# A change to a kernel

A Trainium2 kernel in Tile. Each change is traced through the code before it is run; then its result is given, and at the end why.

## The inputs

From the reference program:

~~~python
D_MODEL = 1024
BATCH = 1
SEQ = 256
DEPTH = 2
D_FF = 2816
HEAD_DIM = 64
N_Q_HEADS = 16
N_KV_HEADS = 2
Q_PER_KV = N_Q_HEADS // N_KV_HEADS
ATTN_WIDTH = N_Q_HEADS * HEAD_DIM
KV_WIDTH = N_KV_HEADS * HEAD_DIM
WINDOW = 128
ATTN_BLOCK = 128
SGU_CHUNK = 128
SGU_GROUPS = 8
SGU_GROUP_CH = 128
SGU_WIDTH = SGU_GROUPS * SGU_GROUP_CH
IN_SPLIT_SIZES = (ATTN_WIDTH, KV_WIDTH, KV_WIDTH, SGU_WIDTH, SGU_WIDTH, D_MODEL, D_MODEL)
IN_WIDTH = sum(IN_SPLIT_SIZES)
IN_SPLIT_POINTS = tuple(int(p) for p in np.cumsum(IN_SPLIT_SIZES)[:-1])
RMS_EPS = 1e-6
LN_EPS = 1e-5
MASK_VALUE = -1e30
N_MEM = 256
MIX_WIDTH = D_MODEL
N_GROUPS = 4
GROUP_WIDTH = MIX_WIDTH // N_GROUPS
CONF_WIDTH = 31
HG_HEADS = 4
HG_DK = GROUP_WIDTH // HG_HEADS
HG_DV = GROUP_WIDTH // HG_HEADS
HG_CHUNK = 64
SC_WIDTH = 3
MLA_HEADS = 4
MLA_NOPE = 64
MLA_ROPE = 32
MLA_V = GROUP_WIDTH // MLA_HEADS
MLA_Q_LORA = 256
MLA_KV_LORA = 128
ROPE_BASE = 10000.0
Q_BLOCK = 128
XA_HEADS = 4
XA_HEAD_DIM = 64
def setup_inputs(seed=0):
    out = dict(first_inputs(seed))
    for name, value in second_inputs(seed + 1).items():
        if name != "x":
            out[name + "_2"] = value
    return out
def setup_inputs(seed=0):
    import zlib
    import numpy as np
    out = dict(_drawn_inputs(seed))
    spreads = {}
    factors = {'attn_sinks': 3.644,
     'sgu_ln_g': 2.894,
     'sgu_ln_b': 7.043,
     'g_mix_2': 4.994,
     'a_dw_b_2': 8.0,
     'a_ln_g_2': 8.0,
     'a_ln_b_2': 8.0,
     'h_onorm_g_2': 8.0,
     'c_dw_b_2': 8.0,
     'm_qa_g_2': 8.0,
     'm_kva_g_2': 8.0,
     'm_qn_g_2': 8.0,
     'm_kn_g_2': 8.0,
     'g_branch_2': 8.0,
     'g_xq_2': 8.0,
     'g_mem_2': 8.0,
     'x_qn_g_2': 8.0,
     'x_kn_g_2': 8.0,
     'g_ffn_2': 8.0}
    for name, (base, spread) in spreads.items():
        noise = np.random.default_rng([zlib.crc32(name.encode()), seed]).standard_normal(out[name].shape)
        drawn = base * np.exp(spread * noise) if base else spread * noise
        out[name] = __import__('jax').numpy.asarray(drawn.astype(out[name].dtype))
    for name, factor in factors.items():
        out[name] = (out[name] * factor).astype(out[name].dtype)
    return out
~~~

## The kernel

This version passes the check below. Parts that the changes do not touch are left out, as marked.

~~~python
from contextlib import ExitStack
import numpy as np
import concourse.bass as bass
import concourse.tile as tile
from concourse import mybir
F32 = mybir.dt.float32
F32R = mybir.dt.float32r
I32 = mybir.dt.int32
U8 = mybir.dt.uint8
AF = mybir.ActivationFunctionType
ALU = mybir.AluOpType
AX = mybir.AxisListType
P = 128
DEPTH = 2
ADD, SUB, MUL, MAX = ALU.add, ALU.subtract, ALU.mult, ALU.max
# ... lines 16 to 21 left out
def _consts():
    i = np.arange(P)
    ident = np.eye(P, dtype=np.float32)
# ... lines 25 to 27 left out
    ones = np.ones((P, P), np.float32)
    c00 = (np.eye(P) - 1.0 / 256).astype(np.float32)
    c01 = np.full((P, P), -1.0 / 256, np.float32)
    sel = np.zeros((P, 16), np.float32)
# ... lines 32 to 38 left out
    sel[64:, 6] = np.tile(inv, 4)
# ... lines 40 to 57 left out
SW = np.concatenate([np.arange(16, 32), np.arange(16)])
AH = np.concatenate([np.concatenate([np.arange(64) + 64 * c, np.arange(64) + 64 * (8 + c)]) for c in range(8)])
def layout(**inp):
    A = {k: np.asarray(v) for k, v in inp.items()}
    D = {}
# ... lines 63 to 96 left out
    pv = []
    for l in range(DEPTH):
# ... lines 99 to 103 left out
        D[f"xwkv_{l}"] = np.stack(_tiles(A["x_wkv_2"][l], [hk, hk + 64], 8))
        D[f"xwo_{l}"] = np.concatenate(_tiles(A["x_wo_2"][l], c4, 2), axis=1)
        D[f"fw1_{l}"] = np.stack(_tiles(A["f_w13_2"][l], ff, 8))
        D[f"fw2_{l}"] = np.stack(_tiles(A["f_w2_2"][l], c4, 22))
        e = lambda n: A[n + "_2"][l]
        rope = lambda g: np.concatenate([g, g[64 + SW]])
        taps = lambda w: np.concatenate([w[:, :P].T, w[:, P:].T], axis=1)
        pv.append(np.concatenate([_cols(v) for v in (
            e("g_mix"), e("a_ln_g"), e("a_ln_b"), e("a_dw_b"), e("h_onorm_g"), e("c_dw_b"), e("m_qa_g"), e("m_kva_g"),
# ... lines 113 to 118 stand in the diff
    def __init__(self, tc, ctx, I, out, dbg=None):
        self.tc, self.nc, self.I, self.O, self.dbg = tc, tc.nc, I, out, dbg
        nc = tc.nc
        self.V, self.S, self.G, self.T = nc.vector, nc.scalar, nc.gpsimd, nc.tensor
        pool = lambda n, b, **k: ctx.enter_context(tc.tile_pool(name=n, bufs=b, **k))
        self.cp = pool("const", 1)
        self.wr = pool("wraw", 3)
        self.wh = pool("whi", 4)
        self.wl = pool("wlo", 4)
        self.u2 = pool("u2", 26)
# ... lines 129 to 135 stand in the diff
        return self.u2.tile(list(shape), dt, tag="u2", name="u2")
    def quad(self, dt=F32, shape=(P, 4, 256)):
        return self.u4.tile(list(shape), dt, tag="u4", name="u4")
    def tmp(self, shape=(P, 512)):
        return self.tp.tile(list(shape), F32, tag="t", name="t")
    def aux(self, shape):
        return self.ax.tile(list(shape), F32, tag="ax", name="ax")
    def sm(self, n, tag):
        return self.sp.tile([P, n], F32, tag=tag, name=tag)
    def consts(self):
        nc, I = self.nc, self.I
        cf = self.cp.tile([P, 6 * P + 16], F32, name="cf")
        nc.sync.dma_start(out=cf, in_=I["cf"][:, :6 * P + 16])
        self.ident, self.s_le_t, self.cmask, self.ones, self.c00, self.c01 = (
            cf[:, i * P:(i + 1) * P] for i in range(6))
        self.sel = lambda i, n=1: cf[:, 6 * P + i:6 * P + i + n]
# ... lines 152 to 160 left out
        pv = self.cp.tile([P, DEPTH * NPV1], F32, name="pv1")
# ... lines 162 to 171 left out
    def pvec(self, l, name, c, half=False):
        o = l * NPV1 + PV1[name] + c
        return (self.hp1 if half else self.pv1)[:, o:o + 1]
    def wload(self, src, n):
        raw = self.wr.tile([P, 2048], F32, tag="wr", name="wr")
        self.nc.sync.dma_start(out=raw[:, :n], in_=src)
        parts = []
        for o in range(0, n, 1024):
            m = min(1024, n - o)
            hi = self.wh.tile([P, 1024], F32R, tag="wh", name="wh")
# ... lines 182 to 191 left out
    def mm3(self, out, a, b, start, stop):
        T = self.T
        T.matmul(out, a[0], b[0], start=start, stop=False, skip_group_check=True)
        T.matmul(out, a[0], b[1], start=False, stop=False, skip_group_check=True)
        T.matmul(out, a[1], b[0], start=False, stop=stop, skip_group_check=True)
    def gemm(self, srcs, ks, x, width=256):
        ps = self.mm.tile([P, width // P, 256], F32, tag="mm", name="mm")
        nk = ks[-1][1]
        for src, (k0, k1) in zip(srcs, ks):
            w = self.wload(src, (k1 - k0) * width)
            for k in range(k0, k1):
                for m in range(width // P):
                    self.mm3(ps[:, m, :], w((k - k0) * width + m * P, P), x(k), k == 0 and m == 0, k == nk - 1)
        return ps
    def gemm_tok(self, src, nk, x, width=256):
        ps = self.mm.tile([P, 2, width], F32, tag="mm", name="mm")
        w = self.wload(src, nk * width)
        for k in range(nk):
            for b in range(2):
                xb = tuple(a[:, b * P:(b + 1) * P] for a in x(k))
                self.mm3(ps[:, b, :], xb, w(k * width, width), k == 0 and b == 0, k == nk - 1)
        return ps
    def split(self, src, g=None, dst=None):
        u = dst() if dst else self.unit(F32R, (P, 2, 256))
        hi, lo = u[:, 0, :], u[:, 1, :]
        if g is None:
            self.S.copy(hi, src)
            self.V.tensor_tensor(lo, src, hi.bitcast(F32), SUB)
        else:
            self.S.activation(hi, src, AF.Copy, scale=g)
            self.V.scalar_tensor_tensor(lo, src, g, hi.bitcast(F32), MUL, SUB)
        return hi, lo
    def pairs(self):
        free = []
        def get():
            if not free:
                t = self.quad(F32R, (P, 2, 2, 256))
# ... lines 229 to 238 stand in the diff
            if n <= 2:
                for i in range(n):
                    c = slice(i, i + 1)
                    V.scalar_tensor_tensor(out[:, c], q[:, c], u[:, c], q[:, c], MUL, MUL)
            else:
                V.tensor_tensor(out, q, u, MUL)
                V.tensor_tensor(out, out, q, MUL)
        vsq(h, z, v, False)
        V.scalar_tensor_tensor(h, h, -10.0 / 3, h, ADD, MUL)
        V.scalar_tensor_tensor(z, h, 5.0, z, ADD, MUL)
        vsq(h, z, w, True)
        V.scalar_tensor_tensor(y, h, 0.5625, z, ADD, MUL)
        return y
    def ssq_tok(self, sqs):
        ps = self.aux([P, 2])
        for i, q in enumerate(sqs):
            for b in range(2):
                self.T.matmul(ps[:, b:b + 1], q[:, b * P:(b + 1) * P], self.ones[:, 0:1],
                              start=i == 0 and b == 0, stop=i == len(sqs) - 1, skip_group_check=True)
        return ps
    def rowb(self, r):
        ps = self.aux([P, 256])
# ... lines 261 to 263 left out
    def rowb_sb(self, r):
        ps = self.rowb(r)
        t = self.rp.tile([P, 256], F32, tag="rb", name="rb")
        self.S.copy(t, ps)
        return t
    def add_sq(self, a, sq):
        if a is None:
            return sq
        t = self.tmp()
        self.G.tensor_tensor(t, a, sq, ADD)
        return t
    def fold(self, a):
        t = self.tmp((P, 256))
        self.G.tensor_tensor(t, a[:, :256], a[:, 256:], ADD)
        return t
    def square(self, src):
# ... lines 280 to 296 stand in the diff
        rb = self.rowb(r)
        old, self.xs = self.xs, [None] * 4
        def update(c):
            j, h = divmod(c, 2)
            if h == 0:
                self.xs[j] = self.unit(F32, (P, 2, 256))
            t = self.tmp((P, 256))
            self.V.scalar_tensor_tensor(t, ys[j][:, h, :], gcol(c), rb, MUL, MUL)
            self.G.tensor_tensor(self.xs[j][:, h, :], old[j][:, h, :], t, ADD)
        return update
    def y_evac(self, ps):
        y = self.unit(F32, (P, 2, 256))
        sq = self.square(ps)
        self.V.tensor_copy(y, ps)
        return y, sq
    def scale_evac(self, ps, rb):
        t = self.tmp((P, 2, 256))
        self.V.tensor_tensor(t, ps, rb[:, None, :].to_broadcast([P, 2, 256]), MUL)
        return t
    def ffn(self, w1, w2, x, rb):
        acts, room = [], self.pairs()
        for j in range(22):
            ps = self.gemm([w1[j]], [(0, 8)], x)
            t = self.scale_evac(ps, rb)
            s = self.tmp((P, 256))
            self.S.activation(s, t[:, 0, :], AF.Silu)
            p = self.tmp((P, 256))
            self.G.tensor_tensor(p, s, t[:, 1, :], MUL)
            acts.append(self.split(p, dst=room))
        for m in range(4):
            ks = [(0, 8), (8, 16), (16, 22)]
# ... lines 328 to 337 stand in the diff
        for h in range(2):
            k = slice(h * 64, h * 64 + 64)
            pa = self.aux([P, 3, P])
            T.matmul(pa[:, 0, :], qc[k, 0:P], kT[k, 0:P], start=True, stop=True)
            T.matmul(pa[:, 1:3, :], qc[k, P:256], kT[k, :], start=True, stop=True)
            V.tensor_tensor(s[:, h, :], pa[:, 0, :], self.cmask, ADD)
            S.copy(s[:, 2 + h, :], pa[:, 1, :])
            V.copy_predicated(s[:, 2 + h, :], self.cm, pa[:, 2, :])
        o = l * 32 + c * 4
        m, nm, den, es = self.sm(4, "am"), self.sm(4, "an"), self.sm(4, "ad"), self.sm(4, "ae")
# ... lines 348 to 351 left out
        for i in range(4):
            S.activation(p[:, i, :], s[:, i, :], AF.Exp, bias=nm[:, i:i + 1], scale=0.125,
                         accum_out=den[:, i:i + 1])
# ... lines 355 to 360 left out
        pt = self.aux([P, 4, P])
        for i in range(4):
            T.transpose(pt[:, i, :], p[:, i, :], self.ident)
        t = self.ap_.tile([P, 3, 2, P], F32, tag="pt", name="pt")
# ... lines 365 to 367 left out
        po = self.aux([P, 256])
        for h in range(2):
            k = slice(h * 64, h * 64 + 64)
            T.matmul(po[k, 0:P], vb[:, 0, k], t[:, 0, h, :], start=True, stop=True)
            T.matmul(po[k, P:256], vb[:, 1, k], t[:, 1, h, :], start=True, stop=False)
            T.matmul(po[k, P:256], vb[:, 0, k], t[:, 2, h, :], start=False, stop=True)
        return self.split(po, dst=room)
    def mix1(self, l):
        V, S, T, G, I = self.V, self.S, self.T, self.G, self.I
        wt, bs = self.quad(F32, (P, 8, P)), self.quad(F32, (P, 8, P))
# ... lines 378 to 384 stand in the diff
        for j in range(4):
            ps = self.gemm([win[j]], K8, x)
            u = self.unit(F32, (P, 2, 256))
            V.tensor_tensor(u, ps, rb[:, None, :].to_broadcast([P, 2, 256]), MUL)
            q += [u[:, 0, :], u[:, 1, :]]
        ps = self.gemm([win[4]], K8, x)
        kv = self.unit(F32, (P, 2, 256))
        V.tensor_tensor(kv, ps, rb[:, None, :].to_broadcast([P, 2, 256]), MUL)
        pv = self.aux([P, 2, P])
        for b in range(2):
            T.transpose(pv[:, b, :], kv[:, 1, b * P:(b + 1) * P], self.ident)
        vb = self.ap_.tile([P, 2, P], F32, tag="vb", name="vb", bufs=1)
# ... lines 397 to 404 left out
        gates, ya, room = [], [], self.pairs()
# ... lines 406 to 413 left out
        for j in range(4):
            ps = self.gemm_tok(win[13 + j], 8, x)
            for b in range(2):
                S.activation(vg[b][j // 2][:, (j % 2) * 256:(j % 2) * 256 + 256], ps[:, b, :], AF.Gelu,
                             scale=r[:, b:b + 1])
        for b in range(2):
            st = self.sm(12, "st")
# ... lines 421 to 424 left out
            rs = self.rstd(mv[:, 1:2], 1, 1.0, 1e-5)
# ... lines 426 to 451 left out
        mg, room = [], self.pairs()
        half = self.cp_half
# ... lines 454 to 461 left out
        ev = [self.y_evac(self.gemm([I[f"wo_{l}"][j]], K8, lambda k: mg[k])) for j in range(4)]
        self.update = self.post_norm([e[0] for e in ev], [e[1] for e in ev], lambda c: self.pvec(l, "mp", c))
    def p2(self, l, name, c=0, n=1):
        o = l * NPV2 + PV2[name] + c
        return self.pv2[:, o:o + n]
    def rope_tables(self):
        V = self.V
        R = slice(64, 128)
# ... lines 470 to 486 left out
        t = self.cp.tile([P, 256], F32, name="rope")
        self.S.activation(t[R], a[R], AF.Sin)
        V.tensor_scalar(t[R], t[R], self.sel(8)[R], None, MUL)
        self.rope = t
    def lower_bounds(self):
        V = self.V
# ... lines 493 to 497 left out
        self.S.activation(e0, e0, AF.Exp)
        self.S.activation(e1, e1, AF.Exp)
        V.tensor_tensor(e0, e0, e1, ADD)
        V.reciprocal(e0, e0)
        V.tensor_tensor(e1, e1, e0, MUL)
        t = self.cp.tile([P, 12], F32, name="lb")
        V.tensor_scalar(t[:, 0:4], e1, 0.5, 0.5, MUL, ADD)
# ... lines 505 to 584 stand in the diff
            t = self.tmp((P, 256))
            self.V.scalar_tensor_tensor(t, y[:, c, :], self.p2(l, "gb", 2 * i + c), rb, MUL, MUL)
            out.append(self.split(t))
        return out
    def hgrn(self, l, qs, th, v):
        V, S, T, G = self.V, self.S, self.T, self.G
        u = lambda: self.unit(F32, (P, 2, 256))
# ... lines 592 to 628 left out
        tok = lambda a, n: slice(a, a + n)
        row = lambda h: slice(h * 64, h * 64 + 64)
        acc = self.hp.tile([P, 2, 4, 32], F32, tag="acc", name="acc")
        def small(i, km, qm):
# ... lines 633 to 649 left out
        diag = [self.unit(F32, (P, 4, P)) for h in range(2)]
        off = [self.unit(F32, (P, 2, 2, P)) for h in range(2)]
# ... lines 652 to 654 left out
        for m in (32, 64):
            step(m // 2)
            for h in range(2):
                ps = self.aux([P, 4, m])
                for i in range(P // m):
                    p0, t0 = i * m, (i ^ 1) * m
                    kt, qt = (kb, qb) if i & 1 else (kf, qf)
                    for c in range(2):
                        for b in range(2):
                            T.matmul(ps[p0:p0 + m, c * 2 + b, :], kt[row(h), c, tok(b * P + p0, m)],
                                     qt[row(h), c, tok(b * P + t0, m)], start=True, stop=True)
                for i in range(P // m):
                    p0, t0 = i * m, (i ^ 1) * m
                    S.copy(diag[h][p0:p0 + m, :, t0:t0 + m], ps[p0:p0 + m])
        step(64)
        for h in range(2):
            ps = self.aux([P, 2, 2, P])
            for c in range(2):
# ... lines 673 to 686 stand in the diff
            a = self.mp.tile([P, 256], F32, tag=f"cv{n}{c}", name="cv")
            self.V.tensor_scalar(a, h[:, c, 0:256], w(c * n), b(c), MUL, ADD)
            for k in range(1, n):
                if False:
                    t = self.tp.tile([P, 256], F32, tag="cvp", name="cvp", bufs=3)
                    self.S.activation(t, h[:, c, k:k + 256], AF.Copy, scale=w(c * n + k))
                    self.G.tensor_tensor(a, a, t, ADD)
                else:
# ... lines 695 to 730 stand in the diff
        g = lambda j: self.gemm([w[j]], [(0, 8)], x)
        cat = [None] * 4
        f2 = lambda t: t.rearrange("p a b -> p (a b)")
        rbc = rb[:, None, :].to_broadcast([P, 2, 256])
        ha = self.unit(F32, (P, 2, 256))
        V.tensor_tensor(ha, g(0), rbc, MUL)
        t = self.scale_evac(g(1), rb)
        S.activation(t, t, AF.Tanh, scale=0.5)
        hpad = self.mp.tile([P, 2, 286], F32, tag="hpad", name="hpad")
        G.memset(hpad[:, :, 0:15], 0.0)
# ... lines 741 to 747 stand in the diff
            h = self.unit(F32, (P, 2, 256))
            S.activation(h, t, AF.Tanh, scale=0.5)
            th.append(h)
        qps = g(6)
        qsb = self.unit(F32, (P, 2, 256))
        S.copy(f2(qsb), f2(qps))
        ps = self.gemm_tok(w[7], 8, x)
# ... lines 755 to 763 stand in the diff
        cpad = self.mp.tile([P, 2, 258], F32, tag="cpad", name="cpad")
        G.memset(cpad[:, :, 0:1], 0.0)
        G.memset(cpad[:, :, 257:258], 0.0)
        G.tensor_tensor(cpad[:, :, 1:257], t, rbc, MUL)
# ... lines 768 to 791 stand in the diff
            T.matmul(pc[:, c, :], self.c00, ca[c], start=True, stop=False)
            T.matmul(pc[:, c, :], self.c01, ca[1 - c], start=False, stop=True)
        sq = self.square(pc)
        xc = self.tmp((P, 2, 256))
        V.tensor_copy(xc, pc)
        ra = self.rstd(self.ssq_tok([sq[:, 0:256], sq[:, 256:512]]), 2, 1.0 / 256, 1e-6)
        rba = self.rowb(ra)
        ya = self.unit(F32, (P, 2, 256))
        for c in range(2):
            t = self.tmp((P, 256))
            V.scalar_tensor_tensor(t, xc[:, c, :], self.p2(l, "alg", c), rba, MUL, MUL)
            V.tensor_scalar(t, t, self.p2(l, "alb", c), None, ADD)
# ... lines 804 to 815 stand in the diff
        xq = [self.split(cq[:, c, :], self.p2(l, "qa", c)) for c in range(2)]
        sqk = self.square(ck)
        xk = [self.split(ck[:, 0, :], self.p2(l, "kva"))]
        R, R2, H = slice(64, 96), slice(96, 128), slice(64, 128)
        krr = self.unit(F32, (P, 2, 256))
        V.scalar_tensor_tensor(krr[H, 0, :], ck[H, 1, :], self.p2(l, "kn")[H], self.rope[H], MUL, MUL)
        V.tensor_copy(krr[R, 1, :], krr[R2, 0, :])
        V.tensor_tensor(krr[R, 1, :], krr[R, 0, :], krr[R, 1, :], ADD)
        V.tensor_copy(krr[R2, 1, :], krr[R, 1, :])
        st = self.aux([P, 8])
        for b in range(2):
            t = slice(b * P, b * P + P)
            t2 = slice(256 + b * P, 256 + b * P + P)
# ... lines 829 to 843 stand in the diff
            qps = self.aux([P, 2, 256])
# ... lines 845 to 851 stand in the diff
            for h in range(2):
                self.mm3(kps[:, h, :], wk((2 * c + h) * P, P), xk[0], h == 0, True)
            S.copy(f2(kh[0:64, 2 * c:2 * c + 2, :]), f2(kps[0:64]))
            S.activation(f2(skh[:, 2 * c:2 * c + 2, :]), f2(kps), AF.Square)
        pv = self.aux([P, 2, 256])
        for b in range(2):
# ... lines 858 to 866 stand in the diff
            for h in range(4):
# ... lines 868 to 906 stand in the diff
            xn = self.unit(F32, (P, 2, 256))
            self.V.tensor_tensor(xn, ps, self.xs[j], ADD)
            new.append(xn)
# ... lines 910 to 925 stand in the diff
            ps = self.mm.tile([P, 2, 256], F32, tag="mm", name="mm")
            for k in range(2):
                for m in range(2):
                    self.mm3(ps[:, m, :], w(j * 512 + k * 256 + m * P, P), o[k], k == 0 and m == 0, k == 1)
# ... lines 930 to 936 stand in the diff
        hf = self.cp.tile([P, 1], F32, name="half")
        self.V.memset(hf, 0.5)
# ... lines 939 to 944 stand in the diff
            self.xs.append(u)
        self.rope_tables()
        self.lower_bounds()
        if stop != 10:
            with self.tc.tile_pool(name="attn", bufs=2) as self.ap_:
                for l in range(DEPTH):
# ... lines 951 to 953 left out
                    if stop == l:
                        for c in range(8):
                            self.update(c)
# ... lines 957 to 962 stand in the diff
                    self.ffn2(l)
        for j in range(4):
            self.nc.sync.dma_start(out=self.O[:, j * 512:(j + 1) * 512],
                                   in_=self.xs[j].rearrange("p a b -> p (a b)"))
def kernel(**inputs):
# ... lines 968 to 971 left out
    I = {k: nc.dram_tensor(k, a.shape, mybir.dt.from_np(a.dtype), kind="ExternalInput").ap() for k, a in arrays.items()}
# ... lines 973 to 978 left out
~~~

## The check

Each version is built for the chip and then run in the instruction-level simulator with its race detector on. The run must end, and the outputs must be finite and agree with the reference within bounds. A version can fail by a data race, a semaphore race, a deadlock, NaN or inf, wrong values, a read of memory that it has not written, or a refusal by the build. The simulator fills memory that was never written with NaN and refuses most reads of bytes that still belong to an earlier tile. Tile gives a tile its slot at its first write; tiles of one tag take their slots in the order in which the code first writes them, while other ready work may be reordered; a deadlock over slots is found when the kernel is built.

## Change 1, to the kernel above

~~~diff
--- before.py
+++ after.py
@@ -113,6 +113,7 @@
             e("g_branch"), e("g_xq"), e("g_mem"), e("g_ffn"), np.tile(e("x_qn_g"), 2), np.tile(e("x_kn_g"), 2),
             rope(e("m_qn_g")), rope(e("m_kn_g")), np.concatenate([e("m_kn_g")[:64], np.ones(64, np.float32)]))] + [taps(e("a_dw_w")), taps(e("c_dw_w"))]
             + [_cols(A["h_gamma_2"][:, d].reshape(-1)) for d in range(2)], axis=1))
+    D["onorm"] = A["h_onorm_g_2"]
     D["pv2"] = np.ascontiguousarray(np.concatenate(pv, axis=1))
     return D
 class Net:
@@ -129,7 +130,7 @@
         self.u4 = pool("u4", 11)
         self.tp = pool("tmp", 5)
         self.rp = pool("rowb", 4)
-        self.sp = pool("small", 4)
+        self.sp = pool("small", 3)
         self.mm = pool("psmm", 3, space=bass.MemoryType.PSUM)
         self.ax = pool("psax", 5, space=bass.MemoryType.PSUM)
     def unit(self, dt=F32, shape=(P, 512)):
@@ -229,10 +230,13 @@
                 free.extend([t[:, 0], t[:, 1]])
             return free.pop(0)
         return get
-    def rstd(self, src, n, scale, eps):
+    def rstd(self, src, n, scale=None, eps=None):
         V = self.V
-        v, w, z, h, y = (self.sm(n, f"{t}{n}") for t in "vwzhy")
-        V.tensor_scalar(v, src, scale, eps, MUL, ADD)
+        w, z, h, y = (self.sm(n, f"{t}{n}") for t in "wzhy")
+        v = src
+        if scale is not None:
+            v = self.sm(n, f"v{n}")
+            V.tensor_scalar(v, src, scale, eps, MUL, ADD)
         V.tensor_scalar(z.bitcast(I32), v.bitcast(I32), -0.5, float(0x5F3759DF), MUL, ADD)
         V.tensor_scalar(w, v, -27.0 / 1024, None, MUL)
         def vsq(out, q, u, last):
@@ -280,17 +284,25 @@
         sq = self.tmp()
         self.S.activation(sq, src.rearrange("p a b -> p (a b)"), AF.Square)
         return sq
+    def sum_sq(self):
+        a = None
+        for j in range(4):
+            a = self.add_sq(a, self.square(self.xs[j]))
+        return self.ssq_tok([self.fold(a)])
+    def eps_of(self, st):
+        e = self.sm(2, "eD")
+        self.V.tensor_scalar(e, st, 1e-6 / 1024, 1e-12, MUL, ADD)
+        return e
     def pre_norm(self, gcol, update=None):
-        x, a = [], None
+        x = []
         for j in range(4):
             for c in (2 * j, 2 * j + 1):
                 if update:
                     update(c)
                 x.append(self.split(self.xs[j][:, c % 2, :], gcol(c)))
-        for j in range(4):
-            a = self.add_sq(a, self.square(self.xs[j]))
-        r = self.rstd(self.ssq_tok([self.fold(a)]), 2, 1.0 / 1024, 1e-6)
-        return (lambda k: x[k]), r, self.rowb_sb(r)
+        st = self.sum_sq()
+        r = self.rstd(st, 2, 1.0 / 1024, 1e-6)
+        return (lambda k: x[k]), r, self.rowb_sb(r), st
     def post_norm(self, ys, sqs, gcol):
         a = self.add_sq(self.add_sq(sqs[0], sqs[1]), sqs[2])
         r = self.rstd(self.ssq_tok([self.fold(a), sqs[3][:, :256], sqs[3][:, 256:]]), 2, 1.0 / 1024, 1e-6)
@@ -328,10 +340,15 @@
             srcs = [w2[m][:, a * 256:b * 256] for a, b in ks]
             yield self.gemm(srcs, ks, lambda k: acts[k])
     def ffn1(self, l, n):
-        x, r, rb = self.pre_norm(lambda c: self.pvec(l, f"f{n}g", c), self.update)
-        ev = [self.y_evac(ps) for ps in self.ffn(self.I[f"f{n}w1_{l}"], self.I[f"f{n}w2_{l}"], x, rb)]
+        x, r, rb, st = self.pre_norm(lambda c: self.pvec(l, f"f{n}g", c), self.update)
+        ev, fill = [], self.fill()
+        for j, ps in enumerate(self.ffn(self.I[f"f{n}w1_{l}"], self.I[f"f{n}w2_{l}"], x, rb)):
+            ev.append(self.y_evac(ps))
+            if j == 2:
+                fill()
         self.update = self.post_norm([e[0] for e in ev], [e[1] for e in ev],
                                      lambda c: self.pvec(l, f"f{n}p", c, True))
+        fill()
     def attn_chunk(self, l, c, qc, kT, vb, room):
         V, S, T = self.V, self.S, self.T
         s = self.ap_.tile([P, 4, P], F32, tag="s", name="s")
@@ -378,7 +395,7 @@
         self.nc.sync.dma_start(out=wt.rearrange("p a b -> p (a b)"), in_=I[f"sguw_{l}"])
         self.nc.sync.dma_start(out=bs.rearrange("p a b -> p (a b)"), in_=I[f"sgub_{l}"].partition_broadcast(P))
         G.tensor_tensor(wt, wt, self.s_le_t[:, None, :].to_broadcast([P, 8, P]), MUL)
-        x, r, rb = self.pre_norm(lambda c: self.pvec(l, "mg", c), self.update)
+        x, r, rb, st = self.pre_norm(lambda c: self.pvec(l, "mg", c), self.update)
         win = I[f"win_{l}"]
         K8 = [(0, 8)]
         q = []
@@ -505,80 +522,75 @@
         V.tensor_scalar(t[:, 4:8], e1, -0.5, 0.5, MUL, ADD)
         V.tensor_scalar(t[:, 8:12], e1, 0.5, -0.5, MUL, ADD)
         self.lb = t
-    def scaled_rstd(self, ps, n, scale, eps, s, s2):
-        v = self.sm(n, f"w{n}")
-        self.V.scalar_tensor_tensor(v, ps, scale, s2, MUL, MUL)
-        r = self.rstd(v, n, 1.0, eps)
-        o = self.sm(n, f"o{n}")
-        self.V.tensor_tensor(o, r, s, MUL)
-        return o
-    def row_of(self, out, r, heads=None):
+    def row_of(self, out, r):
         if r.shape[1] == 1:
             r = r.to_broadcast([P, P])
         self.T.transpose(out, r, self.ident)
-    def head_norm(self, ps, sc, sc2):
-        V, S, T = self.V, self.S, self.T
+    def head_rstd(self, ps, e):
         sq = self.tmp((P, 2, 256))
-        S.activation(sq, ps, AF.Square)
+        self.S.activation(sq, ps, AF.Square)
         st = self.aux([P, 8])
         for c in range(2):
             for b in range(2):
-                T.matmul(st[:, (b * 2 + c) * 2:(b * 2 + c) * 2 + 2], sq[:, c, b * P:(b + 1) * P], self.sel(3, 2),
-                         start=True, stop=True)
+                self.T.matmul(st[:, (b * 2 + c) * 2:(b * 2 + c) * 2 + 2], sq[:, c, b * P:(b + 1) * P],
+                              self.sel(3, 2), start=True, stop=True)
         v = self.sm(8, "hv")
-        V.tensor_scalar(v, st, 1.0 / 64, None, MUL)
-        for b in range(2):
-            V.tensor_scalar(v[:, b * 4:b * 4 + 4], v[:, b * 4:b * 4 + 4], sc2[:, b:b + 1], None, MUL)
-        r = self.rstd(v, 8, 1.0, 1e-6)
-        for b in range(2):
-            V.tensor_scalar(r[:, b * 4:b * 4 + 4], r[:, b * 4:b * 4 + 4], sc[:, b:b + 1], None, MUL)
-        rx = self.tmp((P, 8, 64))
-        V.tensor_copy(rx, r[:, :, None].to_broadcast([P, 8, 64]))
-        rx = rx.rearrange("p a b -> p (a b)")
-        rb = self.aux([P, 2, 256])
+        h4 = lambda t: t.rearrange("p (b h) -> p b h", b=2)
+        self.V.scalar_tensor_tensor(h4(v), h4(st), 1.0 / 64, e[:, :, None].to_broadcast([P, 2, 4]), MUL, ADD)
+        return self.rstd(v, 8)
+    def attend(self, q, k, v, scale, rq):
+        V, S, T = self.V, self.S, self.T
+        sc, nsc, den = self.sm(8, "tq"), self.sm(8, "tn"), self.sm(8, "td")
+        V.tensor_scalar(sc, rq, scale, None, MUL)
+        V.tensor_scalar(nsc, rq, -scale, None, MUL)
+        bh = lambda t: t.rearrange("p (b h) -> p b h", b=2)
+        po = self.aux([P, 2, 256])
+        out = self.unit(F32, (P, 2, 256))
+        for h in range(4):
+            ps = self.aux([P, 2, 256])
+            for b in range(2):
+                T.matmul(ps[:, b, :], q(h)[:, b * P:(b + 1) * P], k(h), start=True, stop=True)
+            m = self.sm(2, "tm")
+            V.tensor_reduce(m, ps, AX.X, MAX)
+            V.tensor_tensor(m, m, bh(nsc)[:, :, h], MUL)
+            p = self.unit(F32, (P, 2, 256))
+            for b in range(2):
+                o = b * 4 + h
+                S.activation(p[:, b, :], ps[:, b, :], AF.Exp, bias=m[:, b:b + 1], scale=sc[:, o:o + 1],
+                             accum_out=den[:, o:o + 1])
+            pt = self.aux([P, 2, 2, P])
+            for j in range(2):
+                for b in range(2):
+                    T.transpose(pt[:, j, b, :], p[:, b, j * P:(j + 1) * P], self.ident)
+            t = self.unit(F32, (P, 2, 2, P))
+            f4 = lambda t: t.rearrange("p j b t -> p (j b t)")
+            (S.copy if h & 1 else V.tensor_copy)(f4(t), f4(pt))
+            for b in range(2):
+                for j in range(2):
+                    T.matmul(po[:, b, h * 64:h * 64 + 64], t[:, j, b, :], v[:, j, h * 64:h * 64 + 64],
+                             start=h == 0 and b == 0 and j == 0, stop=j == 1, skip_group_check=True)
+        V.reciprocal(den, den)
+        f8 = lambda t: t.rearrange("p b (h d) -> p (b h) d", h=4)
+        V.tensor_tensor(f8(out), f8(po), den[:, :, None].to_broadcast([P, 8, 64]), MUL)
+        return out
+    def untok(self, t, g=lambda c: None):
+        ps = self.aux([P, 2, 256])
+        out = []
         for c in range(2):
             for b in range(2):
-                self.row_of(rb[:, c, b * P:(b + 1) * P], rx[:, (b * 2 + c) * P:(b * 2 + c + 1) * P])
-        rs = self.tmp((P, 2, 256))
-        S.copy(rs, rb)
-        return rs
-    def attend(self, q, k, v, scale):
-        V, S, T = self.V, self.S, self.T
-        for c in range(2):
-            po = self.aux([P, 256])
-            for h in range(2):
-                ps = self.aux([P, 2, 256])
-                for b in range(2):
-                    T.matmul(ps[:, b, :], q(2 * c + h)[:, b * P:(b + 1) * P], k(2 * c + h), start=True, stop=True)
-                m, den = self.sm(2, "tm"), self.sm(2, "td")
-                V.tensor_reduce(m, ps, AX.X, MAX)
-                V.tensor_scalar(m, m, -scale, None, MUL)
-                p = self.unit(F32, (P, 2, 256))
-                for b in range(2):
-                    S.activation(p[:, b, :], ps[:, b, :], AF.Exp, bias=m[:, b:b + 1], scale=scale,
-                                 accum_out=den[:, b:b + 1])
-                V.reciprocal(den, den)
-                for b in range(2):
-                    V.tensor_scalar(p[:, b, :], p[:, b, :], den[:, b:b + 1], None, MUL)
-                pt = self.aux([P, 2, 2, P])
-                for j in range(2):
-                    for b in range(2):
-                        T.transpose(pt[:, j, b, :], p[:, b, j * P:(j + 1) * P], self.ident)
-                t = self.unit(F32, (P, 2, 256))
-                S.copy(t.rearrange("p j t -> p (j t)"), pt.rearrange("p j b t -> p (j b t)"))
-                o = (2 * c + h) * 64
-                for j in range(2):
-                    T.matmul(po[h * 64:h * 64 + 64, :], v[:, j, o:o + 64], t[:, j, :], start=j == 0, stop=j == 1)
-            yield po
-    def group_norm(self, l, i, y, sc=None, sc2=None, half=False):
+                self.T.transpose(ps[:, c, b * P:(b + 1) * P], t[:, b, c * P:(c + 1) * P], self.ident)
+            out.append(self.split(ps[:, c, :], g(c)))
+        return out
+    def group_norm(self, l, i, y, e=None):
         sq = self.tmp((P, 2, 256))
         self.S.activation(sq, y, AF.Square)
         st = self.ssq_tok([sq[:, 0, :], sq[:, 1, :]])
-        if half:
-            r = self.rstd(st, 2, 0.25 / 256, 1e-6)
-            self.V.tensor_scalar(r, r, 0.5, None, MUL)
+        if e is None:
+            r = self.rstd(st, 2, 1.0 / 256, 4e-6)
         else:
-            r = self.scaled_rstd(st, 2, 1.0 / 256, 1e-6, sc, sc2)
+            v = self.sm(2, "gv")
+            self.V.scalar_tensor_tensor(v, st, 1.0 / 256, e, MUL, ADD)
+            r = self.rstd(v, 2)
         rb = self.rowb(r)
         out = []
         for c in range(2):
@@ -673,14 +685,16 @@
                 T.matmul(ps[:, c, 0, :], kf[row(h), c, 0:P], qf[row(h), c, P:256], start=True, stop=True)
                 T.matmul(ps[:, c, 1, :], kb[row(h), c, P:256], qb[row(h), c, 0:P], start=True, stop=True)
             S.copy(off[h].rearrange("p a b t -> p (a b t)"), ps.rearrange("p a b t -> p (a b t)"))
-        for c in range(2):
-            po = self.aux([P, 256])
-            for h in range(2):
-                o = tok((2 * c + h) * 64, 64)
-                for b in range(2):
-                    T.matmul(po[row(h), b * P:(b + 1) * P], v[:, b, o], diag[h][:, c * 2 + b, :], start=True, stop=False)
-                    T.matmul(po[row(h), b * P:(b + 1) * P], v[:, 1 - b, o], off[h][:, c, 1 - b, :], start=False, stop=True)
-            yield po
+        po = self.aux([P, 2, 256])
+        for b in range(2):
+            for c in range(2):
+                for h in range(2):
+                    o = tok((2 * c + h) * 64, 64)
+                    T.matmul(po[:, b, o], diag[h][:, c * 2 + b, :], v[:, b, o], start=b == c == h == 0, stop=False,
+                             skip_group_check=True)
+                    T.matmul(po[:, b, o], off[h][:, c, 1 - b, :], v[:, 1 - b, o], start=False, stop=True,
+                             skip_group_check=True)
+        return po
     def conv(self, h, w, n, b):
         out = []
         for c in range(2):
@@ -695,36 +709,51 @@
                     self.V.scalar_tensor_tensor(a, h[:, c, k:k + 256], w(c * n + k), a, MUL, ADD)
             out.append(a)
         return out
-    def mem_kv(self, l):
+    def mem_part(self, l, i):
         V, S, T = self.V, self.S, self.T
-        ms = [self.quad(), self.quad()]
-        for i in range(2):
-            self.nc.sync.dma_start(out=ms[i].rearrange("p a b -> p (a b)"),
-                                   in_=self.I["mem"][:, i * 1024:i * 1024 + 1024])
-        if l == 0:
+        ms = [self.unit(F32, (P, 2, 256)) for j in range(4)]
+        for j in range(4):
+            self.nc.sync.dma_start(out=ms[j].rearrange("p a b -> p (a b)"), in_=self.I["mem"][:, j * 512:j * 512 + 512])
+        if self.rm is None:
             a = None
             for j in range(4):
-                a = self.add_sq(a, self.square(ms[j // 2][:, (j % 2) * 2:(j % 2) * 2 + 2, :]))
-            r = self.rstd(self.ssq_tok([self.fold(a)]), 2, 1.0 / 1024, 1e-6)
-            self.rm = self.cp.tile([P, 4], F32, name="rm")
-            V.tensor_copy(self.rm[:, 0:2], r)
-            V.tensor_tensor(self.rm[:, 2:4], r, r, MUL)
-        xm = [self.split(ms[c // 4][:, c % 4, :], self.p2(l, "gmem", c)) for c in range(8)]
-        w = self.I[f"xwkv_{l}"]
-        ps = self.gemm([w[0]], [(0, 8)], lambda k: xm[k])
-        rs = self.head_norm(ps, self.rm[:, 0:2], self.rm[:, 2:4])
-        kx = self.cp.tile([P, 2, 256], F32, tag="kx", name="kx")
-        V.scalar_tensor_tensor(kx, ps, self.p2(l, "xkn"), rs, MUL, MUL)
-        ps = self.gemm_tok(w[1], 8, lambda k: xm[k])
-        vx = self.cp.tile([P, 2, 256], F32, tag="vx", name="vx")
-        for b in range(2):
-            S.activation(vx[:, b, :], ps[:, b, :], AF.Copy, scale=self.rm[:, b:b + 1])
-        return kx, vx
+                a = self.add_sq(a, self.square(ms[j]))
+            st = self.ssq_tok([self.fold(a)])
+            self.rm, self.em = self.cp.tile([P, 2], F32, name="rm"), self.cp.tile([P, 2], F32, name="em")
+            V.tensor_scalar(self.em, st, 1e-6 / 1024, 1e-12, MUL, ADD)
+            V.tensor_copy(self.rm, self.rstd(st, 2, 1.0 / 1024, 1e-6))
+        xm = [self.split(ms[c // 2][:, c % 2, :], self.p2(l, "gmem", c)) for c in range(8)]
+        w = self.I[f"xwkv_{l}"][i]
+        t = self.cp.tile([P, 2, 256], F32, tag=f"mem{l}{i}", name="mem")
+        self.mem[l, i] = t
+        yield
+        if i:
+            ps = self.gemm_tok(w, 8, lambda k: xm[k])
+            for b in range(2):
+                S.activation(t[:, b, :], ps[:, b, :], AF.Copy, scale=self.rm[:, b:b + 1])
+        else:
+            ps = self.gemm([w], [(0, 8)], lambda k: xm[k])
+            S.copy(t, ps)
+            r = self.head_rstd(ps, self.em)
+            rx = self.tmp((P, 8, 64))
+            V.tensor_copy(rx, r[:, :, None].to_broadcast([P, 8, 64]))
+            rx = rx.rearrange("p a b -> p (a b)")
+            rb = self.aux([P, 2, 256])
+            for c in range(2):
+                for b in range(2):
+                    self.row_of(rb[:, c, b * P:(b + 1) * P], rx[:, (b * 2 + c) * P:(b * 2 + c + 1) * P])
+            g = self.sm(1, "kg")
+            V.tensor_tensor(g, self.p2(l, "xkn"), self.p2(l, "xqn"), MUL)
+            V.scalar_tensor_tensor(t, t, g, rb, MUL, MUL)
+        yield
+    def fill(self):
+        g = next(self.parts, None)
+        return (lambda: next(g)) if g else (lambda: None)
     def mix2(self, l):
         V, S, T, G, I = self.V, self.S, self.T, self.G, self.I
-        x, r, rb = self.pre_norm(lambda c: self.p2(l, "gm", c), self.update)
+        x, r, rb, st = self.pre_norm(lambda c: self.p2(l, "gm", c), self.update)
         self.update = None
-        r2 = self.sm(2, "r2")
+        r2, eD = self.sm(2, "r2"), self.eps_of(st)
         V.tensor_tensor(r2, r, r, MUL)
         self.lo_pool = True
         w = I[f"w2in_{l}"]
@@ -741,7 +770,7 @@
         G.memset(hpad[:, :, 271:286], 0.0)
         V.scalar_tensor_tensor(ha, t, 1.0, ha, ADD, MUL)
         V.tensor_scalar(hpad[:, :, 15:271], ha, 0.5, None, MUL)
-        yd = self.latent(l, g(2), g(3), r, r2)
+        yd = self.latent(l, g(2), g(3), r, r2, eD)
         th = []
         for j in range(2):
             t = self.scale_evac(g(4 + j), rb)
@@ -755,9 +784,14 @@
         vb = self.unit(F32, (P, 2, 256))
         for b in range(2):
             S.activation(vb[:, b, :], ps[:, b, :], AF.Copy, scale=r[:, b:b + 1])
+        po = self.hgrn(l, qsb, th, vb)
+        f8 = lambda t: t.rearrange("p b (h d) -> p (b h) d", h=4)
+        on = self.mp.tile([P, 256], F32, tag="on", name="on")
+        self.nc.sync.dma_start(out=on, in_=I["onorm"][l:l + 1, :].partition_broadcast(P))
+        so = self.tmp((P, 2, 256))
+        S.activation(so, po, AF.Square)
         yo = self.unit(F32, (P, 2, 256))
-        for c, po in enumerate(self.hgrn(l, qsb, th, vb)):
-            S.copy(yo[:, c, :], po)
+        V.tensor_tensor(yo, po, on[:, None, :].to_broadcast([P, 2, 256]), MUL)
         gc = self.scale_evac(g(8), rb)
         t = self.tmp((P, 2, 256))
         V.tensor_tensor(t, gc, g(9), MUL)
@@ -768,24 +802,46 @@
         ps = g(10)
         gbs = self.unit(F32, (P, 2, 256))
         S.copy(f2(gbs), f2(ps))
-        sg = self.scale_evac(g(11), rb)
+        ps = self.gemm_tok(w[11], 8, x)
         t = self.tmp((P, 2, 256))
-        S.activation(t, sg, AF.Tanh, scale=0.5)
-        gs = self.unit(F32, (P, 2, 256))
-        V.scalar_tensor_tensor(gs, t, 1.0, sg, ADD, MUL)
-        rs = self.head_norm(yo, r, r2)
+        rh = self.sm(2, "rh")
+        V.tensor_scalar(rh, r, 0.5, None, MUL)
+        for b in range(2):
+            S.activation(t[:, b, :], ps[:, b, :], AF.Tanh, scale=rh[:, b:b + 1])
+        gs = self.tmp((P, 2, 256))
+        V.scalar_tensor_tensor(gs, t, 1.0, ps, ADD, MUL)
         yb = self.unit(F32, (P, 2, 256))
-        for c in range(2):
-            t = self.tmp((P, 256))
-            V.scalar_tensor_tensor(t, yo[:, c, :], self.p2(l, "on", c), rs[:, c, :], MUL, MUL)
-            G.tensor_tensor(yb[:, c, :], t, gs[:, c, :], MUL)
-        cat[1] = self.group_norm(l, 1, yb, half=True)
-        cat[3] = self.group_norm(l, 3, yd, self.ones[:, 0:2], self.ones[:, 0:2])
+        G.tensor_tensor(yb, yo, gs, MUL)
+        sp = self.tmp((P, 2, 256))
+        S.activation(sp, yb, AF.Square)
+        s8, p8, rc, ms, fb, p2, e4 = (self.sm(n, t) for n, t in (
+            (8, "bs"), (8, "bp"), (8, "br"), (10, "bm"), (8, "bf"), (2, "bq"), (2, "be")))
+        bh = lambda t: t.rearrange("p (b h) -> p b h", b=2)
+        V.tensor_reduce(s8, f8(so), AX.X, ADD)
+        V.scalar_tensor_tensor(bh(ms[:, 0:8]), bh(s8), 1.0 / 64, eD[:, :, None].to_broadcast([P, 2, 4]), MUL, ADD)
+        V.reciprocal(rc, ms[:, 0:8])
+        V.tensor_scalar(e4, eD, 4.0, None, MUL)
+        V.tensor_reduce(p8, f8(sp), AX.X, ADD)
+        V.tensor_tensor(p8, p8, rc, MUL)
+        V.tensor_reduce(p2, bh(p8), AX.X, ADD)
+        V.scalar_tensor_tensor(ms[:, 8:10], p2, 1.0 / 256, e4, MUL, ADD)
+        y = self.rstd(ms, 10)
+        V.tensor_tensor(bh(fb), bh(y[:, 0:8]), y[:, 8:10, None].to_broadcast([P, 2, 4]), MUL)
+        V.tensor_tensor(f8(yb), f8(yb), fb[:, :, None].to_broadcast([P, 8, 64]), MUL)
+        cat[1] = self.untok(yb, lambda c: self.p2(l, "gb", 2 + c))
+        sd = self.sm(2, "sd")
+        t = self.tmp((P, 2, 256))
+        for b in range(2):
+            S.activation(t[:, b, :], yd[:, b, :], AF.Square, accum_out=sd[:, b:b + 1])
+        rd = self.rstd(sd, 2, 1.0 / 256, 1e-6)
+        for b in range(2):
+            V.tensor_scalar(yd[:, b, :], yd[:, b, :], rd[:, b:b + 1], None, MUL)
+        cat[3] = self.untok(yd, lambda c: self.p2(l, "gb", 6 + c))
         cc = self.conv(cpad, lambda i: self.p2(l, "cdw", i), 3, lambda c: self.p2(l, "cdb", c))
         yc = self.unit(F32, (P, 2, 256))
         for c in range(2):
             G.tensor_tensor(yc[:, c, :], cc[c], gbs[:, c, :], MUL)
-        cat[2] = self.group_norm(l, 2, yc, r, r2)
+        cat[2] = self.group_norm(l, 2, yc, eD)
         ca = self.conv(hpad, lambda i: self.p2(l, "adw", i), 31, lambda c: self.p2(l, "adb", c))
         pc = self.aux([P, 2, 256])
         for c in range(2):
@@ -804,12 +860,12 @@
             t2 = self.tmp((P, 256))
             S.activation(t2, t, AF.Tanh, scale=0.5)
             V.scalar_tensor_tensor(ya[:, c, :], t2, 1.0, t, ADD, MUL)
-        cat[0] = self.group_norm(l, 0, ya, half=True)
+        cat[0] = self.group_norm(l, 0, ya)
         order = [2, 3, 6, 7, 4, 5, 0, 1]
         xs = [cat[k // 2][k % 2] for k in order]
         self.residual([self.gemm([I[f"w2o_{l}"][j]], [(0, 8)], lambda k: xs[k]) for j in range(4)])
         self.lo_pool = False
-    def latent(self, l, cq, ck, r, r2):
+    def latent(self, l, cq, ck, r, r2, eD):
         V, S, T, G, I = self.V, self.S, self.T, self.G, self.I
         f2 = lambda t: t.rearrange("p a b -> p (a b)")
         sqq = self.square(cq)
@@ -829,15 +885,17 @@
             for o, q, s in ((b, [sqq[:, t], sqq[:, t2]], 0), (2 + b, [sqk[:, t]], 1), (4 + b, [sqk[:, t2]], 2)):
                 for i, a in enumerate(q):
                     T.matmul(st[:, o:o + 1], a, self.sel(s), start=i == 0, stop=i == len(q) - 1)
-        rr, rr2, s6 = self.sm(4, "rr"), self.sm(4, "rr2"), self.sm(6, "s6")
-        for i in range(3):
-            V.tensor_tensor(s6[:, 2 * i:2 * i + 2], st[:, 2 * i:2 * i + 2], r2, MUL)
-        y = self.rstd(s6[:, 0:4], 4, 1.0, 1e-6)
-        for i in range(2):
-            V.tensor_tensor(rr[:, 2 * i:2 * i + 2], y[:, 2 * i:2 * i + 2], r, MUL)
-        V.tensor_tensor(rr2, rr, rr, MUL)
+        dd, ms, kr2 = self.sm(4, "dd"), self.sm(18, "ms"), self.sm(2, "kr2")
+        bh = lambda t: t.rearrange("p (b h) -> p b h", b=2)
+        bc4 = lambda t: t[:, :, None].to_broadcast([P, 2, 4])
+        V.tensor_tensor(bh(dd), bh(st[:, 0:4]), eD[:, None, :].to_broadcast([P, 2, 2]), ADD)
+        V.tensor_tensor(ms[:, 16:18], dd[:, 2:4], r2, MUL)
+        V.tensor_tensor(kr2, st[:, 4:6], ms[:, 16:18], MUL)
+        V.tensor_scalar(dd, dd, 1e-6, None, MUL)
+        V.scalar_tensor_tensor(kr2, kr2, 1.0 / 96, dd[:, 2:4], MUL, ADD)
         wq = self.wload(I[f"wuq_{l}"], 1024)
         wk = self.wload(I[f"wukv_{l}"], 512)
+        bc = lambda t, n, h: t[:, None, :].to_broadcast([n, h, 256])
         qh, sqh, kh, skh = (self.quad() for _ in range(4))
         G.tensor_copy(kh[H], krr[H, 1, None, :].to_broadcast([64, 4, 256]))
         for c in range(2):
@@ -845,7 +903,8 @@
             for h in range(2):
                 for k in range(2):
                     self.mm3(qps[:, h, :], wq(k * 512 + (2 * c + h) * P, P), xq[k], k == 0 and h == 0, k == 1)
-            S.copy(f2(qh[:, 2 * c:2 * c + 2, :]), f2(qps))
+            S.activation(f2(qh[:, 2 * c:2 * c + 2, :]), f2(qps), AF.Copy, scale=self.p2(l, "qn"))
+            V.tensor_tensor(qh[H, 2 * c:2 * c + 2, :], qh[H, 2 * c:2 * c + 2, :], bc(self.rope[H], 64, 2), MUL)
             S.activation(f2(sqh[:, 2 * c:2 * c + 2, :]), f2(qps), AF.Square)
         for c in range(2):
             kps = self.aux([P, 2, 256])
@@ -858,9 +917,6 @@
             xb = tuple(a[:, b * P:(b + 1) * P] for a in xk[0])
             wv = tuple(a.rearrange("p (h d) -> p h d", d=P)[:, :, 64:] for a in wk(0, 512))
             self.mm3(pv[:, b, :], xb, wv, b == 0, True)
-        vd = self.unit(F32, (P, 2, 256))
-        for b in range(2):
-            S.activation(vd[:, b, :], pv[:, b, :], AF.Copy, scale=rr[:, 2 + b:3 + b])
         st = self.aux([P, 16])
         for b in range(2):
             t = slice(b * P, b * P + P)
@@ -868,39 +924,28 @@
                 o = b * 4 + h
                 T.matmul(st[:, o:o + 1], sqh[:, h, t], self.sel(5), start=True, stop=True)
                 T.matmul(st[:, 8 + o:9 + o], skh[:, h, t], self.sel(3), start=True, stop=True)
-        ms = self.sm(16, "ms")
-        for b in range(2):
-            V.tensor_scalar(ms[:, b * 4:b * 4 + 4], st[:, b * 4:b * 4 + 4], rr2[:, b:b + 1], None, MUL)
-            V.tensor_scalar(ms[:, 8 + b * 4:12 + b * 4], st[:, 8 + b * 4:12 + b * 4], rr2[:, 2 + b:3 + b],
-                            s6[:, 4 + b:5 + b], MUL, ADD)
-        y = self.rstd(ms, 16, 1.0 / 96, 1e-6)
-        rq = self.sm(8, "rq")
+        V.scalar_tensor_tensor(bh(ms[:, 0:8]), bh(st[:, 0:8]), 1.0 / 96, bc4(dd[:, 0:2]), MUL, ADD)
+        V.scalar_tensor_tensor(bh(ms[:, 8:16]), bh(st[:, 8:16]), 1.0 / 96, bc4(kr2), MUL, ADD)
+        y = self.rstd(ms, 18)
+        rrk, sg, rkr = self.sm(2, "rrk"), self.sm(2, "sg"), self.sm(8, "rkr")
+        V.tensor_tensor(rrk, y[:, 16:18], r, MUL)
+        V.tensor_tensor(sg, y[:, 16:18], ms[:, 16:18], MUL)
+        V.tensor_tensor(bh(rkr), bh(y[:, 8:16]), bc4(sg), MUL)
+        vd = self.unit(F32, (P, 2, 256))
+        for b in range(2):
+            S.activation(vd[:, b, :], pv[:, b, :], AF.Copy, scale=rrk[:, b:b + 1])
         rk = self.hp.tile([P, 8, 2, 64], F32, tag="rk", name="rk")
-        for b in range(2):
-            V.tensor_scalar(rq[:, b * 4:b * 4 + 4], y[:, b * 4:b * 4 + 4], rr[:, b:b + 1], None, MUL)
-            for i, s in enumerate((rr[:, 2 + b:3 + b], r[:, b:b + 1])):
-                V.tensor_scalar(rk[:, b * 4:b * 4 + 4, i, :], y[:, 8 + b * 4:12 + b * 4, None].to_broadcast([P, 4, 64]),
-                                s, None, MUL)
-        bc = lambda t, n, h: t[:, None, :].to_broadcast([n, h, 256])
+        for i, t in enumerate((y[:, 8:16, None], rkr[:, :, None])):
+            V.tensor_copy(rk[:, :, i, :], t.to_broadcast([P, 8, 64]))
         for c in range(2):
             hs = slice(2 * c, 2 * c + 2)
             ps = self.aux([P, 2, 256])
             for h in range(2):
                 for b in range(2):
                     o = b * 4 + 2 * c + h
-                    self.row_of(ps[:, h, b * P:(b + 1) * P], rq[:, o:o + 1])
-            V.scalar_tensor_tensor(f2(qh[:, hs, :]), f2(qh[:, hs, :]), self.p2(l, "qn"), f2(ps), MUL, MUL)
-            V.tensor_tensor(qh[H, hs, :], qh[H, hs, :], bc(self.rope[H], 64, 2), MUL)
-            ps = self.aux([P, 2, 256])
-            for h in range(2):
-                for b in range(2):
-                    o = b * 4 + 2 * c + h
                     self.row_of(ps[:, h, b * P:(b + 1) * P], rk[:, o].rearrange("p a b -> p (a b)"))
             V.scalar_tensor_tensor(f2(kh[:, hs, :]), f2(kh[:, hs, :]), self.p2(l, "kn1"), f2(ps), MUL, MUL)
-        yd = self.unit(F32, (P, 2, 256))
-        for c, po in enumerate(self.attend(lambda h: qh[:, h, :], lambda h: kh[:, h, :], vd, 96 ** -0.5)):
-            S.copy(yd[:, c, :], po)
-        return yd
+        return self.attend(lambda h: qh[:, h, :], lambda h: kh[:, h, :], vd, 96 ** -0.5, y[:, 0:8])
     def residual(self, pss):
         new = []
         for j, ps in enumerate(pss):
@@ -910,16 +955,17 @@
         self.xs = new
     def cross(self, l):
         V, S, T, I = self.V, self.S, self.T, self.I
-        x, r, rb = self.pre_norm(lambda c: self.p2(l, "gxq", c))
-        r2 = self.sm(2, "r2")
-        V.tensor_tensor(r2, r, r, MUL)
-        ps = self.gemm([I[f"xwq_{l}"]], [(0, 8)], x)
-        rs = self.head_norm(ps, r, r2)
+        x = []
+        for c in range(8):
+            x.append(self.split(self.xs[c // 2][:, c % 2, :], self.p2(l, "gxq", c)))
+        eD = self.eps_of(self.sum_sq())
+        ps = self.gemm([I[f"xwq_{l}"]], [(0, 8)], lambda k: x[k])
         qx = self.unit(F32, (P, 2, 256))
-        V.scalar_tensor_tensor(qx, ps, self.p2(l, "xqn"), rs, MUL, MUL)
-        kx, vx = self.mem_kv(l)
+        V.tensor_copy(qx, ps)
+        rq = self.head_rstd(ps, eD)
+        kx, vx = self.mem[l, 0], self.mem[l, 1]
         hd = lambda t: (lambda h: t[(h % 2) * 64:(h % 2) * 64 + 64, h // 2, :])
-        o = [self.split(po) for po in self.attend(hd(qx), hd(kx), vx, 0.125)]
+        o = self.untok(self.attend(hd(qx), hd(kx), vx, 0.125, rq))
         w = self.wload(I[f"xwo_{l}"], 2048)
         pss = []
         for j in range(4):
@@ -930,7 +976,7 @@
             pss.append(ps)
         self.residual(pss)
     def ffn2(self, l):
-        x, r, rb = self.pre_norm(lambda c: self.p2(l, "gff", c))
+        x, r, rb, st = self.pre_norm(lambda c: self.p2(l, "gff", c))
         self.residual(self.ffn(self.I[f"fw1_{l}"], self.I[f"fw2_{l}"], x, rb))
     def run(self, stop=None):
         self.consts()
@@ -939,6 +985,8 @@
         self.cp_half = hf
         self.lo_pool = False
         self.xs, self.update = [], None
+        self.rm, self.mem = None, {}
+        self.parts = (self.mem_part(l, i) for l in range(DEPTH) for i in range(2))
         for j in range(4):
             u = self.unit(F32, (P, 2, 256))
             self.nc.sync.dma_start(out=u.rearrange("p a b -> p (a b)"), in_=self.I["x"][:, j * 512:(j + 1) * 512])
@@ -957,6 +1005,8 @@
                         break
         if stop in (None, 10):
             with self.tc.tile_pool(name="pads", bufs=1) as self.mp, self.tc.tile_pool(name="hgrn", bufs=1) as self.hp:
+                for g in self.parts:
+                    next(g), next(g)
                 for l in range(DEPTH):
                     self.mix2(l)
                     self.cross(l)
~~~

### Trace

1. The diff, in order.
- `layout`: new DRAM input `onorm`.
- Pools: `small` goes from 4 to 3 buffers; `tmp` stays `pool("tmp", 5)`.
- `rstd`: optional scale; without it `v = src`.
- `sum_sq`, `eps_of` and `pre_norm`: the sum of squares is factored out, and `st` (a PSUM `ax` tile) is also returned.
- `ffn1`: calls `fill()` after the third output block and again after `post_norm`.
- `scaled_rstd` and `head_norm` are replaced by `head_rstd`; `attend` becomes token-major with one `po` bank; `untok` is new; `group_norm` takes `e`.
- `hgrn`: returns one `po` of [128,2,256].
- `mem_kv` becomes the generator `mem_part`.
- `mix2`, `latent` and `cross`: new scale algebra and small tags.
- `run`: `self.parts` holds four generators, and leftovers are drained before the second stage.

2. `onorm`. `_cols(e("h_onorm_g"))` was read by `self.p2(l, "on", c)` for c = 0, 1, so a layer holds 256 values and `[l:l+1, :]` is 256 wide. How `partition_broadcast` treats the leading 1 is not printed. This stays open and carries no finding.

3. `small` at 3 buffers. Which result is held longest? In `mix2`, `r` has tag `y2`, and its last read there is `V.tensor_scalar(rh, r, 0.5, None, MUL)`. The printed `y2` requests after it (`rd`, `group_norm`, `ra`) come later. `latent` uses `rstd(ms, 18)`, tag `y18`. `eps_of(st)` reads `st` at once. No printed tag needs four live tiles.

4. `rstd` without scale. `v = src` is read by `v.bitcast(I32)` and `vsq` only; callers pass SBUF tiles (`hv`, `gv`, `ms`), each written by the line before or by all its slices. For `ms` of 18: columns 16:18, 0:8 and 8:16 are written before `self.rstd(ms, 18)`. For `ms` of 10: columns 0:8, then 8:10. Closed.

5. Algebra. With D = mean(x²)+1e-6, `eD` is 1e-6·D, so 1/sqrt(ssq/64 + eD) equals r/sqrt(r²·ssq/64 + 1e-6). The gated branch omits r/2 on `gs`, and `e4` = 4·eD makes up for it. In `st` of `head_rstd` the column is b*4+c*2+h, matching `"p (b h)"`. Closed.

6. `attend` accumulation. `po` is 2 × 256 × 4 = 2048 bytes, one bank. Only h=b=j=0 has `start`. The Trainium skill's PSUM page says such a matmul clears the written bits over the whole bank on the written quadrants, and that a later matmul without it overwrites where the bit is clear. Head 0, b=1, j=0 overwrites; j=1 adds. `hgrn` uses `start=b == c == h == 0` the same way. All 128 partitions are written each time, and columns are disjoint per group. Closed.

7. `untok` splits a PSUM half with one PSUM input per instruction, which the PSUM page's limit for VectorE allows. Transposes do not accumulate onto anything. Closed.

8. `fill` in `ffn1`: which part runs first? `self.parts` yields `mem_part(0, 0)` to the first `ffn1`. `self.rm` was set to None in `run`, so the branch `if self.rm is None:` is taken on that first call. The call sites in lines 951 to 953 are not printed, but `ffn1` is the function that consumes `self.update` and supplies the blocks; the first call meets this branch whatever its l and n.

9. Units at that point: `xs` 4, outputs `y` 3, `ms` 4 and `xm` 8, which is 19 of 26; the `x` units are free once the 22 first-layer gemms have read them. The 11 quads of `u4` are taken by `acts` (22 pairs, two per quad), and `mem_part` uses `unit`, so it does not touch them. Closed.

10. The `t` tag at the same point. Which tiles are live? `y_evac` does `sq = self.square(ps)`, and `square` does `sq = self.tmp()`, tag `t`. Blocks j = 0, 1, 2 leave `sqs[0]`, `sqs[1]` and `sqs[2]` in `ev`. Their only readers are in `post_norm`: `a = self.add_sq(self.add_sq(sqs[0], sqs[1]), sqs[2])`, which the code reaches after the loop. Live: 3 of 5 slots. The tiles of `ffn` itself (`t`, `s`, `p`) are finished by their `split`.

11. Then `fill()` runs `mem_part` up to its first yield. Trip j=0: `self.square(ms[0])` takes slot 4, and `add_sq(None, sq)` returns it. Trip j=1: `self.square(ms[1])` takes slot 5. Then `add_sq` does `t = self.tmp()` and `self.G.tensor_tensor(t, a, sq, ADD)`, a sixth tile of the tag.

12. Can any of the five be released before that write?
- Slots 4 and 5 are read by this very GpSimd add, so they are released only after it.
- `sqs[0]` and `sqs[1]` are released after `post_norm`'s first `add_sq`, which writes its own `self.tmp()`. That tile is later in the order of tag `t`, behind the sixth tile and behind the fourth block's `sqs[3]`.
- `sqs[2]` is released by `post_norm`'s second `add_sq`, which also writes a `t` tile later still.
Could reordering help? First writes within one tag follow code order, so `post_norm`'s add cannot take a slot ahead of the sixth tile. Even out of order it would find no slot, since all five are full.

13. Check against the old count. Without the fill, `sqs[0..3]` are four tiles and the first `add_sq` output is the fifth: exactly 5. After that add, `sqs[0]` and `sqs[1]` free two slots. So the constant 5 fits the old order, and the change inserts a chain needing three (two squares and a sum) while three are held: 6 against 5.

14. Could the third square be read early? `y_evac` also does `self.V.tensor_copy(y, ps)`, which reads `ps`, not `sq`. No printed line reads `sqs` between the loop and `post_norm`.

15. Other parts, briefly. Later fills skip the branch once `rm` exists. The second `fill()` runs after `post_norm`, when the squares are folded, so its `sq` and `rx` tiles find room. `mix2` holds `so`, `t`, `gs` and `sp`, and `V.tensor_reduce(s8, f8(so), AX.X, ADD)` depends on `so` alone, writing a small tile, so its slot can be released. SBUF growth is about 4 KiB in `const` plus 1 KiB for `on`; the total cannot be formed from the printed lines.

16. Weighing. The cycle in tag `t` is certain on every schedule: the sixth tile waits for a slot whose release waits for a later tile of the same tag. It is met while the build allocates slots, before anything runs. The open point on `partition_broadcast` is only possible. The forecast is a deadlock found by the build.

Verdict before the run: it deadlocks (chance of passing: 4 in 100).

### Result

The version deadlocked.

~~~text
DeadlockException: Deadlock detected!
Tile t_2212 (needed by I-2213, InstTensorTensor from kernel.py::277) is waiting for a slot of tag 't' (without tag= or offset=, a tile's tag is its name) of pool 'tmp' (bufs=5); all of that tag's slots are held by t_1863, t_2030, t_2197, t_2208, t_2210.
Tile wh_2782 (needed by I-2784, InstTensorCopy from kernel.py::184) is waiting for a slot of tag 'wh' (without tag= or offset=, a tile's tag is its name) of pool 'whi' (bufs=4); all of that tag's slots are held by wh_2660, wh_2664, wh_2721, wh_2725.
Tile wr_2986 (needed by I-2987, InstDMACopy from kernel.py::178) is waiting for a slot of tag 'wr' (without tag= or offset=, a tile's tag is its name) of pool 'wraw' (bufs=3); all of that tag's slots are held by wr_2780, wr_2841, wr_2902.
If the tiles on a line above must be live at the same time, raise bufs= for their tag or give some of them another tag.
  line 1024, in kernel: with tile.TileContext(nc) as tc, ExitStack() as ctx:
~~~

## Trying a fix

Steps 10 to 13 found this. At `kernel.py::277`, an `InstTensorTensor`, `t_2212` is the sum in `add_sq`; `t_1863`, `t_2030`, `t_2197` are the three held squares and `t_2208`, `t_2210` the memory squares. The wait for `wh_2782` and `wr_2986` is likely downstream. One held square fewer is needed.

~~~diff
--- before.py
+++ after.py
@@ -345,5 +345,5 @@
         for j, ps in enumerate(self.ffn(self.I[f"f{n}w1_{l}"], self.I[f"f{n}w2_{l}"], x, rb)):
             ev.append(self.y_evac(ps))
-            if j == 2:
+            if j == 1:
                 fill()
         self.update = self.post_norm([e[0] for e in ev], [e[1] for e in ev],
~~~

After block 1 only two output squares are held, so two memory squares and their sum make exactly five. Each later sum frees two slots, and the fold fits. Blocks 2 and 3 then bring four squares, and the first sum in `post_norm` is the fifth. No pool grows; units stay near 20 of 26. The remaining risk is a fault that the deadlock hid: the broadcast of `onorm`, the new scale algebra, or `small` at three buffers around left-out lines. Chance of passing: 77 in 100.

The patched version passed the check.

The run confirms that filling after block 1 clears the slot deadlock and that the build and the simulator accept the rest, the `onorm` load included; the patched version was not run on a chip. The patch cures the fault and raises no buffer count. It keeps the fill, one block earlier, so `xm` is held through one block more, and tag `t` still peaks at 5 of 5. Counted as in step 9, the units after block 1 are 4 of `xs`, 2 outputs, 4 of `ms` and 8 of `xm`, which is 18 of 26.

## Why change 1 failed

Rule: a tag's tiles are first written in code order, as the statement of the check says, so a tile cannot wait for a slot whose release needs a later tile of the same tag. Before the change the memory squares were taken in `mem_kv`, called from `cross`, where `ffn1` held no output squares; the four output squares and their first sum just fitted `pool("tmp", 5)`.

On a chip. The build stops while the instructions are being ordered, so no program exists and nothing reaches a chip.

The trace in hindsight. The forecast was right, and steps 10 to 12 decided it.

Step 4 is false in one clause: besides `v.bitcast(I32)` and `vsq`, the line `V.tensor_scalar(w, v, -27.0 / 1024, None, MUL)` also reads `v`; it only reads it, so the step's conclusion stands. Step 7, "Transposes do not accumulate", is unsupported here: the skill's statement covers 1- and 2-byte elements, and these tiles are F32. Step 15 says that the squares are folded when the second `fill()` runs, but `sqs[3]` goes to `ssq_tok` without a fold; those matmuls are its last readers and need no further `t` tile, so its slot is released all the same. Step 8 leans on left-out calls, and `ffn1` is not the only function that consumes `self.update`, since `mix1` passes it to `pre_norm` too; the message agrees with its reading.

The `onorm` load, left open in step 2, stands unaltered in the patched version, which passed, so the simulator accepts it.

To carry over. When a call is inserted into a loop that keeps tiles for a later reduction, count the held tiles of every tag the callee uses, plus the callee's own peak, against `bufs`, and check whether the releasing instruction needs a later tile of that same tag.
